# A change to a kernel

A Trainium2 kernel in raw Bass. Each change is traced through the code before it is run; then its result is given, and at the end why.

## The inputs

From the reference program:

~~~python
D_MODEL = 1024
BATCH = 1
SEQ = 512
DEPTH = 2
HEAD_DIM = 64
ROPE_THETA = 10000.0
Q_BLOCK = 128
A_HEADS = 8
A_KV_HEADS = 2
A_WINDOW = 128
B_HEADS = 4
IDX_HEADS = 4
IDX_DIM = 64
IDX_TOPK_MAX = 256
IDX_W_SCALE = (IDX_HEADS * IDX_DIM) ** -0.5
C_HEADS = 4
C_NOPE = 64
C_ROPE = 32
C_V = 64
C_Q_RANK = 256
C_KV_RANK = 128
A_Q = A_HEADS * HEAD_DIM
A_KV = A_KV_HEADS * HEAD_DIM
B_Q = B_HEADS * HEAD_DIM
B_KV = HEAD_DIM
IDX_Q = IDX_HEADS * IDX_DIM
IN_SPLITS = (A_Q, A_KV, A_KV, B_Q, B_KV, B_KV, IDX_Q, IDX_DIM, IDX_HEADS, C_Q_RANK, C_KV_RANK, C_ROPE)
IN_COLS = A_Q + 2 * A_KV + B_Q + 2 * B_KV + IDX_Q + IDX_DIM + IDX_HEADS + C_Q_RANK + C_KV_RANK + C_ROPE
MIX_WIDTH = A_HEADS * HEAD_DIM + B_HEADS * HEAD_DIM + C_HEADS * C_V
N_EXPERTS = 16
N_GROUPS = 4
EXPERTS_PER_GROUP = N_EXPERTS // N_GROUPS
TOP_K = 2
D_EXPERT = 256
DEEPNORM_ALPHA = (2 * DEPTH) ** 0.25
DEEPNORM_BETA = (8 * DEPTH) ** -0.25
LN_EPS = 1e-5
RMS_EPS = 1e-6
N_A_LAYERS = DEPTH // 2
def setup_inputs(seed=0):
    out = dict(first_inputs(seed))
    for name, value in second_inputs(seed + 1).items():
        if name != "x":
            out[name + "_2"] = value
    return out
def setup_inputs(seed=0):
    import zlib
    import numpy as np
    out = dict(_drawn_inputs(seed))
    spreads = {}
    factors = {'attn_sinks': 6.903, 'c_q_norm_g': 8.0, 'c_kv_norm_g': 8.0}
    for name, (base, spread) in spreads.items():
        noise = np.random.default_rng([zlib.crc32(name.encode()), seed]).standard_normal(out[name].shape)
        drawn = base * np.exp(spread * noise) if base else spread * noise
        out[name] = __import__('jax').numpy.asarray(drawn.astype(out[name].dtype))
    for name, factor in factors.items():
        out[name] = (out[name] * factor).astype(out[name].dtype)
    return out
~~~

## The kernel

This version passes the check below. Parts that the changes do not touch are left out, as marked.

~~~python
from contextlib import ExitStack
import numpy as np
import concourse.bass as bass
from concourse import mybir
F32, F32R, I32 = mybir.dt.float32, mybir.dt.float32r, mybir.dt.int32
ALU = mybir.AluOpType
ACT = mybir.ActivationFunctionType
AX = mybir.AxisListType
P, T, D, L = 128, 512, 1024, 2
KD = D // P
NT = T // P
HD = 64
ALPHA = float((2 * L) ** 0.25)
LN_EPS, RMS_EPS = 1e-5, 1e-6
TOPK = 128
E, TOKG = 16, 4
RING = 2
SLOT = 12 * P + 32
GK = 11
# ... lines 20 to 22 left out
J_ROPE, N_ROPE, J_UP, J_OUT, N_JOBS = 6, 11, 17, 18, 18 + 8
# ... lines 24 to 30 left out
C_IOTA, C_UPPER, C_ONES, C_COL = 0, SLOTS, SLOTS + P, SLOTS + 2 * P
C_THR, C_BASE, C_STEP, C_TILE = C_COL + NTILES, C_COL + NTILES + 3, C_COL + NTILES + 7, C_COL + NTILES + 11
C_COLS = C_TILE + 3
W_FULL, W_KR, W_VA, W_VB, W_UP, W_DOWN = KD * P, KD * 64, KD * P, KD * 68, 12 * P, GK * P
# ... lines 35 to 41 stand in the diff
def build_program(nc, a, out):
    keys_dram = [nc.dram_tensor(f"keys_scratch_{n}", (P, KD * T), F32R, kind="Internal").ap() for n in ("hi", "lo")]
    with ExitStack() as ctx:
        cursor = [(nc.sbuf_base + 63) // 64 * 64]
        def sb(name, shape, dt=F32):
            size = int(np.prod(shape[1:])) * 4
            t = nc.alloc_sbuf_tensor_at(name, shape, dt, offset=cursor[0])
            cursor[0] += (size + 31) // 32 * 32
            assert cursor[0] <= nc.sbuf_usable_end, name
            return t
        def flat(t):
            return t[:, :, :].rearrange("p k t -> p (k t)")
# ... lines 54 to 56 left out
        at_xs_hi = cursor[0]
        xs_hi = sb("xs_hi", [P, KD, T], F32R)
        at_xs_lo = cursor[0]
        xs_lo = sb("xs_lo", [P, KD, T], F32R)
        at_stage = cursor[0]
        stage = sb("w_stage", [P, RING, SLOT])
        at_w_hi = cursor[0]
        w_hi = sb("w_hi", [P, RING, SLOT], F32R)
        at_w_lo = cursor[0]
        w_lo = sb("w_lo", [P, RING, SLOT], F32R)
# ... lines 67 to 71 left out
        tmp = sb("tmp", [P, 2, T])
        at_rot = cursor[0]
# ... lines 74 to 80 left out
        tabs, tabc = sb("rope_tab", [P, 2, T]), sb("rope_tab_c", [P, T])
# ... lines 82 to 91 left out
        cs_hi, cs_lo = sb("c_hi", [P, 3, T], F32R), sb("c_lo", [P, 3, T], F32R)
        qc, kc, krope = sb("q_c", [P, 4, T]), sb("k_c", [P, 4, T]), sb("k_rope", [P, T])
        va, vb, vc = sb("v_a", [P, NT, P]), sb("v_b", [P, NT, 68]), sb("v_c", [P, NT, 256])
# ... lines 95 to 98 left out
        at_cfeat = region1 + N_ROPE * T * 4
        cursor[0] = at_cfeat
        rows_o = sb("rows_o", [P, 2, T])
        sums_a, nmax, sink_e, rinv = (sb(n, [P, 2, 8]) for n in ("prob_sums", "neg_max", "sink_exp", "inv_sums"))
        cursor[0] = region1
        y = sb("y", [P, KD, T])
        cursor[0] += 3 * 2048
        hh = sb("hidden", [P, T])
        cursor[0] = region1 + 18432
        sg = sb("silu", [P, T])
        cursor[0] = region1 + 28672
        region2 = cursor[0]
        hs_hi, hs_lo = sb("h_hi", [P, GK, T], F32R), sb("h_lo", [P, GK, T], F32R)
        cursor[0] = region1
        xg_hi, xg_lo = sb("x_slots_hi", [P, NTILES, D], F32R), sb("x_slots_lo", [P, NTILES, D], F32R)
        region_s = cursor[0]
        sel = sb("sel", [P, NT, SLOTS], F32R)
        cursor[0] = region_s
        selt = sb("sel_t", [P, NTILES, T], F32R)
        gu_stage = [sb("gate_up_stage1", [P, 4, 512])]
        dn_stage = [sb("down_stage0", [P, M_SLOT])]
        rt, pairs = sb("router_work", [P, 8, 64]), sb("router_pairs", [P, 2, 256])
        dc = sb("dispatch_consts", [P, C_COLS])
        gid = sb("group_of_tile", [P, 4], I32)
        g_hi, g_lo = sb("gates_hi", [P, NT * E], F32R), sb("gates_lo", [P, NT * E], F32R)
        def over(t, name, shape, dt=F32, at=0):
            cursor[0] = t + at
            return sb(name, shape, dt)
        gu_stage = [over(at_stage, "gate_up_stage0", [P, 4, 512])] + gu_stage
        dn_stage = dn_stage + [over(at_stage, "down_stage1", [P, M_SLOT], at=8192)]
        def staged(u):
            if u < 4:
                return gu_stage[u // 2][:, :, 256 * (u % 2):256 * (u % 2) + 256]
            return dn_stage[u - 4][:, :].rearrange("p (c n) -> p c n", c=4)
        def gate_or_up(st, i):
            return ps[:, st % 2, :].rearrange("p (f g n) -> p f g n", f=2, g=2)[:, :, i, :]
        def parts(t):
            return t[:, :].rearrange("p (c n) -> p c n", c=4)
        m_hi = [over(at_w_hi, f"moe_hi{i}", [P, M_SLOT], F32R, 4096 * i) for i in range(3)] + \
               [over(at_xs_hi, f"moe_hi{i}", [P, M_SLOT], F32R, 4096 * (i - 3)) for i in range(3, 6)]
        m_lo = [over(at_w_lo, f"moe_lo{i}", [P, M_SLOT], F32R, 4096 * i) for i in range(3)] + \
               [over(at_xs_lo, f"moe_lo{i}", [P, M_SLOT], F32R, 4096 * (i - 3)) for i in range(3, 6)]
        xt_hi, xt_lo = over(at_xs_hi, "x_rows_hi", [P, NT, D], F32R), over(at_xs_lo, "x_rows_lo", [P, NT, D], F32R)
        ht_hi, ht_lo = over(at_xs_hi, "h_turned_hi", [P, 2, 256], F32R, 12288), over(at_xs_lo, "h_turned_lo", [P, 2, 256], F32R, 12288)
        gt2 = over(at_sums, "gates_by_slot", [E, SLOTS])
        gates_t = over(at_rstd, "logits", [E, T])
        slot_row = over(at_rstd, "slot_row", [P, T])
        h_slot, sg_slot = over(at_tmp, "h_slot", [P, 2, 256]), over(at_rot, "silu_slot", [P, 2, 256])
        cursor[0] = region2
# ... lines 148 to 150 left out
        cursor[0] = region0
# ... lines 152 to 155 left out
        dprob_a, dprobt_a = sb("d_prob", [P, 3, 768]), sb("d_prob_t", [P, 768])
        dm_hi, dm_lo = sb("d_mix_hi", [P, 4, T], F32R), sb("d_mix_lo", [P, 4, T], F32R)
        region3 = cursor[0]
        ks_hi, ks_lo = sb("k_in_hi", [P, KD, T], F32R), sb("k_in_lo", [P, KD, T], F32R)
# ... lines 160 to 166 stand in the diff
        FOUR_LO = [w2_lo[:, 0, :], w2_lo[:, 1, :], w_lo[:, 0, 0:W_FULL], w_lo[:, 1, 0:W_FULL]]
        FOUR_BANKS = (0, 1, 5, 6, 7, 4)
# ... lines 169 to 174 stand in the diff
        w_landed = [sem(f"w_landed{s}") for s in range(RING)]
        w_hi_done = sem("w_hi_done")
        w_split = sem("w_split")
        acc_full = sem("acc_full")
        acc_free = [sem(f"acc_free{b}") for b in range(RING)]
# ... lines 180 to 187 left out
        act_copied, heads_ready, qc_ready = sem("act_copied"), sem("heads_ready"), sem("qc_ready")
# ... lines 189 to 192 left out
        ix_full, ix_relu, ix_used = sem("ix_full"), sem("ix_relu"), sem("ix_used")
# ... lines 194 to 236 left out
        COPIES = 12
# ... lines 238 to 276 left out
        BA, UD = list(batches()), [list(units_d(e)) for e in range(2)]
        UN = [dict(un, B=B, last=i == len(ba["units"]) - 1) for B, ba in enumerate(BA) for i, un in enumerate(ba["units"])]
        LAST = [n for n, un in enumerate(UN) if un["last"]]
        IX = [(qt, h) for qt in range(1, NT) for h in range(4)]
# ... lines 281 to 295 left out
        def _(sp):
            def load(jp, s, n, src):
                sp.wait_ge(w_split, 2 * jp + s + 1)
                sp.dma_start(stage[:, s, 0:n], src).then_inc(w_landed[s], 16)
            for s in range(2):
                half = slice(s * KD // 2, (s + 1) * KD // 2)
# ... lines 302 to 308 stand in the diff
                sp.dma_start(dst, src).then_inc(const_landed, 16)
            for l in range(L):
                j = l * JL
                def first_weights(i):
                    kind, n = FIRST[i]
                    src = {"head": lambda: one(a["w_in"], l * 15 + 4 + n), "c": lambda: one(a["w_in"], l * 15 + n),
                           "va": lambda: one(a["w_in"], l * 15 + 3), "vb": lambda: one(a["w_vb"], l),
                           "kr": lambda: one(a["w_kr"], l), "up": lambda: one(a["w_up"], l)}[kind]()
                    load(j + i // 2, i % 2, F_SIZE[kind], src)
# ... lines 318 to 322 left out
                sp.dma_start(flat(lng), one(a["ln"], l)).then_inc(layer_landed, 16)
# ... lines 324 to 328 left out
                sp.wait_ge(w_split, RING + 2 * (j + JL))
# ... lines 330 to 337 left out
                def gate_up_weights(st, i):
                    if st > 0:
                        sp.wait_ge(gu_lo, l * 4 * STEPS + 4 * (st - 1) + 2 * i + 2)
                    src = a["w_gu"][bass.ds(group_of(st // 4) * 16 + (l * 64 + st % 4 * 4), 4), :, 512 * i:512 * i + 512]
                    sp.dma_start(gu_stage[i][:, :, :], src.rearrange("c p n -> p c n")).then_inc(gu_landed[i], 16)
                def down_weights(st, i):
                    if st > 0:
                        sp.wait_ge((dn_lo, dn_lo_pool)[i], l * STEPS + st)
                    src = a["w_dn"][bass.ds(group_of(st // 4) * 8 + (l * 32 + 4 * i), 4), :, 256 * (st % 4):256 * (st % 4) + 256]
                    sp.dma_start(staged(4 + i), src.rearrange("c p n -> p c n")).then_inc(dn_landed[i], 16)
# ... lines 348 to 365 left out
            for name in SECOND:
# ... lines 367 to 377 left out
                elif name == "pool":
# ... lines 379 to 381 left out
                    sp.dma_start(flat(cnt), a["p_cnt"]).then_inc(late_landed, 16)
# ... lines 383 to 406 left out
        def _(pool):
# ... lines 408 to 421 left out
            for l in range(L):
                ahead = 4 if l > 0 else 2
                pool.wait_ge(w_split, RING + 2 * l * JL + ahead)
                for i in range(ahead, 18):
                    jp, s_, n = l * JL + i // 2, i % 2, F_SIZE[FIRST[i][0]]
                    pool.wait_ge(w_hi_done, 2 * jp + s_ + 1)
                    nc.gpsimd.tensor_tensor(w_lo[:, s_, 0:n], stage[:, s_, 0:n], w_hi[:, s_, 0:n].bitcast(F32), ALU.subtract)\
                        .then_inc(w_split, 1)
                    if i == 11:
                        hold(pool, kr_ready, l + 1)
                        pool.drain()
                        for h in range(4):
                            nc.gpsimd.tensor_copy(kc[64:96, h, :], krope[64:96, :]).then_inc(kr_copied, 1)
                        pool.drain()
                add_up(l * 16, x)
                hold(pool, w_split, RING + 2 * (l + 1) * JL)
# ... lines 438 to 443 left out
                for st in range(STEPS):
                    pool.wait_ge(dn_hi, 2 * (l * STEPS + st) + 2)
                    nc.gpsimd.tensor_tensor(m_lo[5][:, :], dn_stage[1][:, :], m_hi[5][:, :].bitcast(F32), ALU.subtract).then_inc(dn_lo_pool, 1)
# ... lines 447 to 453 left out
            for i, ms in enumerate(KEY_TILES):
                hold(pool, hk_split, ms[-1] + 1)
                for half, ahead, d in ((hs_hi, w2_hi, keys_dram[0]), (hs_lo, w2_lo, keys_dram[1])):
                    src = flat(ahead)[:, 0:3 * T] if i == 0 else flat(half)[:, (GK - KD + ms[0]) * T:(GK - KD + ms[-1] + 1) * T]
                    pool.dma_start(d[:, ms[0] * T:(ms[-1] + 1) * T], src).then_inc(hk_stored[i], 16)
# ... lines 459 to 462 left out
            for t, d in ((ks_hi, keys_dram[0]), (ks_lo, keys_dram[1])):
                pool.dma_start(flat(t), d).then_inc(hk_landed, 16)
            add_up(SQ["dilated"])
            hold(pool, place_free, L + 3)
            pool.dma_start(flat(mask_d), a["mask_d"]).then_inc(mask_landed, 16)
# ... lines 468 to 470 left out
        def _(pe):
            def three(o, lh, ll, rh, rl_, start, stop):
                pe.matmul(o, lh, rh, start=start, stop=False)
                pe.matmul(o, lh, rl_, start=False, stop=False)
                return pe.matmul(o, ll, rh, start=False, stop=stop)
# ... lines 476 to 692 left out
            def moe(l, c):
# ... lines 694 to 778 left out
                def back(m, tiles):
# ... lines 780 to 785 left out
                    if NTILES - 1 in tiles:
                        last.then_inc(acc_full, 1)
                pe.wait_ge(selt_ready, (l + 1) * NTILES)
                pe.wait_ge(ys_split, (l + 1) * NTILES - 1)
                for m in range(KD):
                    pe.wait_ge(acc_free[m % 2], c + 17 + m // 2 + 1)
# ... lines 792 to 800 left out
            for l in range(L):
                j, c = l * JL, l * AL
                def index_scores(n):
                    qt, h = IX[n]
                    if n == 0:
                        pe.wait_ge(heads_ready, l * N_ROPE + 3)
                        pe.wait_ge(act_copied, l * COPIES + 1)
                    if n == 1 and l > 0:
                        pe.wait_ge(acc_free[0], c + 4)
                    if n >= 2:
                        pe.wait_ge(ix_relu, l * len(IX) + n - 1)
                    r = slice(64 * (h % 2), 64 * (h % 2) + 64)
# ... lines 813 to 819 left out
                for i in range(2 if l == 0 else 4, 17):
                    late = {2: 2, 3: 2}.get(i // 2, 0) if l > 0 else 0
                    job(j + i // 2, i % 2, c + i // 2 - late, i % 2, xs_hi, xs_lo, M={"kr": 64, "vb": 68}.get(FIRST[i][0], P),
# ... lines 823 to 829 stand in the diff
                        stats(l, [sum2, sum1])
                    if i == 12:
                        spread(3 * l, [RB, MB])
                    for n in range(12):
# ... lines 834 to 858 stand in the diff
                pe.wait_ge(heads_ready, l * N_ROPE + N_ROPE)
                pe.wait_ge(ix_relu, l * len(IX) + len(IX))
                pe.wait_ge(act_copied, l * COPIES + COPIES)
                pe.wait_ge(qc_ready, l * 4 + 4)
# ... lines 863 to 884 left out
                pe.wait_ge(acc_free[1], c + 17)
# ... lines 886 to 898 left out
                last.then_inc(acc_full, 1)
# ... lines 900 to 959 left out
            def dilated():
                j, c = JS["dilated"], AS["dilated"]
                def two_pairs(p2):
                    n_rope, n_unit, n_v = L * N_ROPE + p2 * 12, L * UNITS + p2 * 16, p2 * 6
                    for e in range(2):
# ... lines 965 to 967 left out
                        for i in range(6):
                            hi, lo = (xs_hi, xs_lo) if i < 3 else (ks_hi, ks_lo)
# ... lines 970 to 1005 left out
        def _(act):
            copy = lambda o, i: nc.scalar.activation(o, i, ACT.Copy)
            def split(jp, s, n, free_at=None):
                act.wait_ge(w_landed[s], 16 * jp + 16)
                if free_at is not None:
                    act.wait_ge(acc_full, free_at)
                copy(w_hi[:, s, 0:n], stage[:, s, 0:n]).then_inc(w_hi_done, 1)
# ... lines 1013 to 1020 left out
            def take_x(name):
                for m in range(KD):
                    act.wait_ge(x_new, X_NEW[name] + m + 1)
                    t, hi = x[:, m, :], xs_hi[:, m, :]
                    if name == "dilated":
                        t, hi = by_class(t), by_class(hi, True)
# ... lines 1027 to 1051 left out
            def attend(l):
# ... lines 1053 to 1067 left out
                for n in range(N + 6):
# ... lines 1069 to 1076 left out
                    if n - 4 in LAST:
                        B = LAST.index(n - 4)
# ... lines 1079 to 1155 left out
            def moe(l):
                gu0, st0 = l * 4 * STEPS, l * STEPS
                def hi(st, u):
# ... lines 1159 to 1172 left out
                copy(g_hi[:, :], rt[:, 0, :]).then_inc(g_hi_done, 1)
                by_tile = lambda ap: ap.rearrange("p (a n) -> p a n", n=P)
                for k in range(KD):
                    b, at = 4 * (k % 2), slice(k * P, k * P + P)
                    act.wait_ge(xg_full, 4 * (l * KD + k) + 1)
                    copy(xg_hi[:, 0:NT, at], by_tile(ps[:, b, :])).then_inc(xg_by_act, 1)
                    act.wait_ge(xg_full, 4 * (l * KD + k) + 4)
                    copy(xg_lo[:, NT:NTILES, at], by_tile(ps[:, b + 3, 0:SLOTS - T])).then_inc(xg_by_act, 1)
# ... lines 1181 to 1183 left out
                copy(gt2[:, T:SLOTS], ps[0:E, 1, 0:SLOTS - T]).then_inc(gt_copied, 1)
                act.wait_ge(row_full, l + 1)
                copy(slot_row[:, :], ps[:, 3, :]).then_inc(row_copied, 1)
# ... lines 1187 to 1191 left out
                for st in range(STEPS):
                    act.wait_ge(ht_full, st0 + st + 1)
                    copy(ht_hi[:, st % 2, :], ps[:, 2 + st % 2, 0:256]).then_inc(ht_hi_done, 1)
                    if st + 2 < STEPS:
                        hi(st + 2, 0)
                        hi(st + 2, 1)
                    if st + 2 < STEPS:
                        hi(st + 2, 2)
                        hi(st + 2, 3)
                    if st + 1 < STEPS:
                        silu(st + 1)
                        hi(st + 1, 4)
                        hi(st + 1, 5)
                    if st % 4 == 3:
# ... lines 1206 to 1208 left out
                        copy(xg_hi[:, tile, :], ps[:, b:b + 2, :].rearrange("p b t -> p (b t)")).then_inc(ys_hi_done, 1)
            for m in range(KD):
                if m % 4 == 0:
                    act.wait_ge(x_landed[m // 4], 16)
# ... lines 1213 to 1219 stand in the diff
                act.preload_act_table(ACT.Exp)
                def index_relu(n):
                    qt, h = IX[n]
                    act.wait_ge(ix_full, l * len(IX) + n + 1)
                    if n >= 2:
                        act.wait_ge(ix_used, l * len(IX) + n - 1)
                    nc.scalar.activation(rl[:, n % 2, 0:(qt + 1) * P], ps[:, 6 + n % 2, 0:(qt + 1) * P], ACT.Relu,
                                         scale=1.0 / 16).then_inc(ix_relu, 1)
                for i in range(17):
                    kind, n = FIRST[i]
                    bank = FOUR_BANKS[i] if l > 0 and i < 6 else i % 2
                    if l > 0 and i == 0:
                        for q in (2, 3):
                            split(j + 2, q % 2, F_SIZE[FIRST[q + 2][0]], 2 * c + q + 1)
                    if l > 0 and i < 4:
# ... lines 1235 to 1242 stand in the diff
                        rotate(2 * c + i, i % 2, bank)
                    elif kind == "c":
                        act.wait_ge(acc_full, 2 * c + i + 1)
                        copy(cfeat[:, n, :], ps[:, bank, :]).then_inc(c_copied, 1)
                        act.drain().then_inc(acc_free[i % 2], 1)
                    elif kind in ("va", "vb"):
                        N = P if kind == "va" else 68
                        act.wait_ge(acc_full, 2 * c + i + 1)
                        copy(rot[0:N, i % 2, :], ps[0:N, bank, :]).then_inc(v_evacuated, 1)
                        act.drain().then_inc(acc_free[i % 2], 1)
                    for at, m, N, o, turned in ((4, 0, 68, vb, 6), (9, 1, P, va, 5)):
                        if i == at:
                            act.wait_ge(v_turned, 2 * l + m + 1)
                            copy(flat(o), ps[:, turned, 0:NT * N]).then_inc(act_copied, 1)
# ... lines 1257 to 1277 stand in the diff
                for m in range(KD):
                    if m < 6:
                        split(j + 10 + m // 2, m % 2, W_FULL, 2 * (c + 12) + m + 2)
                    act.wait_ge(acc_free[1 - m % 2], c + 14 + (m + 1) // 2)
                    square(l * 16 + m, m % 2, x[:, m:m + 1, :])
                layer_norm(2 * l + 1, 0)
                act.wait_ge(acc_full, 2 * c + 34)
                copy(gates_t[:, :], ps[0:E, 1, :]).then_inc(logits_copied, 1)
                act.drain().then_inc(acc_free[1], 1)
                act.wait_ge(logits_full, l + 1)
                nc.scalar.activation(rt[:, 1, :], ps[:, STAT, 0:NT * E], ACT.Tanh, scale=0.5).then_inc(r_tanh, 1)
                rows_high(l, 0)
                moe(l)
                for m in range(KD):
                    if m < 4:
                        split_first(j + JL, m, AHEAD[l][m])
                    act.wait_ge(acc_free[m % 2], c + 17 + m // 2 + 2)
# ... lines 1295 to 1299 left out
            def dense(name, after):
# ... lines 1301 to 1308 left out
                for g in range(2):
                    jg, c_g, n_g = j + 15 * g, c + 15 * g, 22 * n + GK * g
                    i0 = 2 - 2 * g
                    if name == "ffn2" and g == 0:
                        for ms in KEY_TILES:
                            silu_pair(jg + i0, c_g + i0, n_g + i0, W_FULL, W_FULL)
                            for m in ms:
                                act.wait_ge(hk_ready, m + 1)
                                copy(by_class(key_place(m)[0], True), by_class(y[:, m, :])).then_inc(hk_hi_done, 1)
# ... lines 1318 to 1382 left out
        def _(v):
            V = nc.vector
            tt, ts, stt = V.tensor_tensor, V.tensor_scalar, V.scalar_tensor_tensor
            def split(jp, s, n):
                v.wait_ge(w_hi_done, 2 * jp + s + 1)
                tt(w_lo[:, s, 0:n], stage[:, s, 0:n], w_hi[:, s, 0:n].bitcast(F32), ALU.subtract).then_inc(w_split, 1)
# ... lines 1389 to 1434 left out
            def low_part(name, m):
                v.wait_ge(xs_hi_done, 8 * FILL[name] + m + 1)
                t, hi, lo = x[:, m, :], xs_hi[:, m, :].bitcast(F32), xs_lo[:, m, :]
                if name == "dilated":
                    t, hi, lo = by_class(t), by_class(hi, True), by_class(lo, True)
                stt(lo, t, ngain[:, GAIN[name], m:m + 1], hi, ALU.mult, ALU.subtract).then_inc(xs_ready, 1)
            def attention_norm(n, f, n0):
# ... lines 1442 to 1450 left out
                for i in range(KD + 3):
# ... lines 1452 to 1456 left out
                    if i >= 3:
                        v.wait_ge(xs_hi_done, 8 * f + i - 2)
                        tt(xs_lo[:, i - 3, :], x[:, i - 3, :], xs_hi[:, i - 3, :].bitcast(F32), ALU.subtract).then_inc(xs_ready, 1)
            def layer_norm(n, f, src, n0, last=False):
# ... lines 1461 to 1467 left out
                for i in range(KD + lag):
                    if i < KD:
                        tt(norm_tile(i), src[:, i, :], ps[:, RB, :], ALU.mult).then_inc(tile_ready, 1)
                    if 1 <= i < KD - 1:
                        tt(src[:, i + 1, :], src[:, i + 1, :], ps[:, MB, :], ALU.add)
                    if i >= lag:
# ... lines 1474 to 1476 left out
                        else:
                            v.wait_ge(xs_hi_done, 8 * f + m + 1)
                            tt(xs_lo[:, m, :], x[:, m, :], xs_hi[:, m, :].bitcast(F32), ALU.subtract).then_inc(xs_ready, 1)
                    v.drain()
            def rope(a2, r, b, dst, cos, sin, bank=None):
                bank = b if bank is None else bank
                v.wait_ge(acc_full, a2 + 1)
                v.wait_ge(rot_ready, r + 1)
                tt(dst, ps[:, bank:bank + 1, :], cos, ALU.mult)
                tt(tmp[:, b:b + 1, :], rot[:, b:b + 1, :], sin, ALU.mult).then_inc(acc_free[b], 1)
                v.drain()
                tt(dst, dst, tmp[:, b:b + 1, :], ALU.add).then_inc(heads_ready, 1)
            def top_round(work):
                v.drain()
                V.max(max8[:, :], work)
                v.drain()
# ... lines 1493 to 1499 stand in the diff
                    ts(work, work, TAKEN * 0.99, MASKED, ALU.is_gt, ALU.mult)
                def mask_scores(n):
                    un = UN[n]
# ... lines 1503 to 1509 left out
                    if un["last"] and BA[un["B"]]["sinks"]:
                        s_ = un["B"] % 2
                        v.drain()
                        tt(sink_e[:, s_, :], nmax[:, s_, :], nsink[:, :], ALU.subtract).then_inc(sink_in, 1)
                def normalise(B):
                    ba, s_ = BA[B], B % 2
                    nh = len(ba["units"])
                    v.wait_ge(p_exp, c0 + LAST[B] + 1)
                    total = sums_a[:, s_, 0:nh]
# ... lines 1519 to 1528 left out
                    if ba["sinks"]:
                        o, src = (ap.rearrange("p (t h d) -> p t h d", t=4, h=2) for ap in (rows_o[:, s_, :], ps[:, 6 + s_, :]))
                        r = r.rearrange("p (h t) -> p t h", h=2).unsqueeze(3).to_broadcast([P, 4, 2, 64])
                    else:
                        o, src = (ap[:, 0:256].rearrange("p (h d) -> p h d", h=4) for ap in (rows_o[:, s_, :], ps[:, 6 + s_, :]))
                        r = r.unsqueeze(2).to_broadcast([P, 4, 64])
                    tt(o, src, r, ALU.mult).then_inc(rows_ready, 1)
# ... lines 1536 to 1715 left out
            def experts(l):
                gu0, st0 = l * 4 * STEPS, l * STEPS
                gate = rt[:, 4, 0:4 * NTILES]
                def lo(st, u):
# ... lines 1720 to 1749 left out
                for st in range(STEPS):
# ... lines 1751 to 1766 left out
                    if st % 4 == 3:
# ... lines 1768 to 1770 left out
                        tt(xg_lo[:, tile, :], ps[:, b:b + 2, :].rearrange("p b t -> p (b t)"), xg_hi[:, tile, :].bitcast(F32),
                           ALU.subtract).then_inc(ys_split, 1)
            def scale_gate(ap, bank=0):
                v.wait_ge(acc_full, 2 * ap + 1)
                tt(tmp[:, 0, :], ps[:, bank, :], rstd[:, :], ALU.mult).then_inc(acc_free[0], 1)
                v.drain().then_inc(gate_scaled, 1)
            def hidden(ap, n, k, bank=1):
                v.drain()
                v.wait_ge(acc_full, 2 * ap + 2)
                tt(hh[:, :], ps[:, bank, :], rstd[:, :], ALU.mult).then_inc(acc_free[1], 1)
# ... lines 1781 to 1787 left out
                tt(hs_lo[:, bass.ds(k, 1), :], h3, hs_hi[:, bass.ds(k, 1), :].bitcast(F32), ALU.subtract).then_inc(h_ready, 1)
            v.sem_inc(w_split, RING)
            for b in range(RING):
                v.sem_inc(acc_free[b], 1)
            v.sem_inc(place_free, 1)
            v.sem_inc(sq_used, 2)
            v.sem_inc(tile_ready, KD)
            for m in range(KD):
                v.wait_ge(xs_hi_done, m + 1)
# ... lines 1797 to 1803 stand in the diff
                ts(ngain[:, GAIN[name], :], ngain[:, GAIN[name], :], 0.5, None, ALU.mult)
            for l in range(L):
                j, c = l * JL, l * AL
                v.wait_ge(layer_landed, l * 48 + 48)
# ... lines 1808 to 1811 left out
                cos, sin = tabs[:, 0:1, :], tabs[:, 1:2, :]
                def index_sum(n):
                    qt, h = IX[n]
                    work, src, wcol = maskb[:, qt, 0:(qt + 1) * P], rl[:, n % 2, 0:(qt + 1) * P], vb[:, qt, 64 + h:65 + h]
                    if n == 0:
                        v.wait_ge(act_copied, l * COPIES + 1)
                        V.tensor_copy(maskb[:, 0, 0:P], mask_c[:, 3 * P:T])
                    v.drain()
                    v.wait_ge(ix_relu, l * len(IX) + n + 1)
                    if h == 0:
                        ts(work, src, wcol, None, ALU.mult).then_inc(ix_used, 1)
                    else:
                        stt(work, src, wcol, work, ALU.mult, ALU.add).then_inc(ix_used, 1)
                    if h == 3:
                        v.drain()
                        stt(work, mask_c[:, (3 - qt) * P:T], CAUSAL / MASKED, work, ALU.mult, ALU.add)
                rounds = [maskb[:, qt, 0:(qt + 1) * P] for qt in range(1, NT) for i in range(TOPK // 8)]
# ... lines 1829 to 1837 stand in the diff
                        rope(2 * c + i, l * N_ROPE + n_rope, i % 2, heads[:, n:n + 1, :], cos, sin,
                             FOUR_BANKS[i] if l > 0 and i < 6 else None)
                        n_rope += 1
                    elif kind == "c":
# ... lines 1842 to 1845 left out
                            tt(sum2[:, :], sum2[:, :], sq[:, 0, :], ALU.add)
                        if n == 2:
                            v.drain().then_inc(stat_in, 1)
# ... lines 1849 to 1855 stand in the diff
                        if 5 + n // 2 == i:
                            index_sum(n)
                    if i == 13:
                        v.wait_ge(rb_full, 3 * l + 1)
# ... lines 1860 to 1862 left out
                    if i == 14:
                        for n in range(3):
                            v.wait_ge(c_hi_done, 3 * l + n + 1)
                            tt(cs_lo[:, n, :], cfeat[:, n, :], cs_hi[:, n, :].bitcast(F32), ALU.subtract).then_inc(c_ready, 1)
# ... lines 1867 to 1880 stand in the diff
                    if m < 6:
                        split(j + 10 + m // 2, m % 2, W_FULL)
                    v.wait_ge(acc_full, 2 * (c + 12) + m + 2)
                    b = 1 - m % 2
                    stt(x[:, m, :], x[:, m, :], ALPHA, ps[:, b, :], ALU.mult, ALU.add).then_inc(acc_free[b], 1)
# ... lines 1886 to 1891 left out
                for m in range(KD):
                    if m < 4:
                        split_first(j + JL, m, AHEAD[l][m])
                    v.wait_ge(acc_full, 2 * c + 34 + m + 1)
                    stt(x[:, m, :], x[:, m, :], ALPHA, ps[:, m % 2, :], ALU.mult, ALU.add).then_inc(acc_free[m % 2], 1)
# ... lines 1897 to 1905 left out
            def residual(name, t, after):
# ... lines 1907 to 1909 left out
                def added(m):
                    tt(x[:, m, :], x[:, m, :], tmp[:, m % 2, :], ALU.add).then_inc(x_new if after else y_final, 1)
# ... lines 1912 to 2010 left out
            def keys_input(ms):
                for m in ms:
                    stt(y[:, m, :], x[:, m, :], ngain[:, GAIN["keys"], m:m + 1], rstd[:, :], ALU.mult, ALU.mult).then_inc(hk_ready, 1)
                for m in ms:
                    v.wait_ge(hk_hi_done, m + 1)
                    hi, lo = key_place(m)
# ... lines 2017 to 2027 left out
            for m in range(KD):
# ... lines 2029 to 2036 left out
                src = u0
                for i in range(g + 1):
                    dst = uw[:, i % 2, :]
                    v.drain()
                    tt(dst[:, 16:16 + T], src[:, 16:16 + T], src[:, 16 - (1 << i):16 + T - (1 << i)], ALU.add)
                    src = dst
# ... lines 2043 to 2097 left out
def first_constants():
# ... lines 2099 to 2102 left out
    tab = np.stack([np.cos(ang), np.sin(ang) * sign], axis=1)
    angc = rope_rows(row % 16, 32, pos)
    signc = np.where(row % 32 < 16, -1.0, 1.0).astype(np.float32)[:, None]
    tabc = np.where((row % 64 < 32)[:, None], np.cos(angc), np.sin(angc) * signc)
# ... lines 2107 to 2126 left out
    return dict(tab=f(tab).reshape(P, -1), tabc=f(tabc), mask_a=f(mask_a), mask_c=f(mask_c), tri=f(tri),
                ident=np.eye(P, dtype=np.float32), mask_d=f(mask_d).reshape(P, -1), dcol=f(dcol), p_cnt=f(cnt))
# ... lines 2129 to 2189 left out
    got = np.asarray(r.results[0]["out_hT"])
    return got.reshape(P, KD, T).transpose(2, 1, 0).reshape(1, T, D)
~~~

## The check

Each version is built for the chip and then run in the instruction-level simulator with its race detector on. The run must end, and the outputs must be finite and agree with the reference within bounds. A version can fail by a data race, a semaphore race, a deadlock, NaN or inf, wrong values, a read of memory that it has not written, or a refusal by the build. The simulator fills memory that was never written with NaN and refuses most reads of bytes that still belong to an earlier tile. The race detector takes semaphore waits and drains, with what follows from them, as order. Queue order serves between TensorE's matmuls and transposes, except in the row-tile case below; on another engine it does not order a compute instruction's write after an earlier compute instruction's read, whatever the distance. It also counts as data races, when nothing orders them, two engines on one PSUM bank and 32-partition quadrant, reads included; two matmuls from different row tiles of one tiling mode into one bank and quadrant; and two Pool instructions in which different Q7 cores both read or both write the same 16 partitions, the cores being counted from each operand's start partition. A wait on an engine's compute instruction covers its earlier compute instructions. Most reads of SBUF or PSUM bytes last written under another tensor's name are refused, padding included.

## Change 1, to the kernel above

~~~diff
--- before.py
+++ after.py
@@ -35,7 +35,7 @@
 FIRST = [("head", 8), ("head", 9), ("head", 10), ("vb", 0), ("c", 0), ("c", 1), ("c", 2), ("kr", 0), ("va", 0), ("head", 4),
          ("head", 0), ("head", 1), ("head", 2), ("head", 3), ("head", 5), ("head", 6), ("head", 7), ("up", 0)]
 F_SIZE = {"head": W_FULL, "c": W_FULL, "va": W_FULL, "vb": W_VB, "kr": W_KR, "up": W_UP}
-ROUNDS_EARLY = {6: 2, 7: 3, 8: 3, 9: 2, 10: 1, 11: 1, 12: 2, 13: 2, 14: 2, 15: 1, 16: 1}
+ROUNDS_EARLY = {6: 2, 7: 3, 8: 3, 9: 2, 10: 1, 11: 1, 12: 2, 13: 2}
 BATCHES = 12
 TWO_PI = (6.28125, 0.0019350051879882812, 3.019916050561733e-07)
 PI_BELOW = 3.1415925
@@ -160,7 +160,9 @@
         cursor[0] = region3
         yd = sb("y_dilated", [P, KD, T])
         w2_hi, w2_lo = sb("w_ahead_hi", [P, 2, W_FULL], F32R), sb("w_ahead_lo", [P, 2, W_FULL], F32R)
+        at_tail = cursor[0]
         dprobt_b = sb("d_prob_t1", [P, 768])
+        sinc = over(at_tail, "rope_sin_c", [P, T])
         dprob = [dprob_a[:, i, :] for i in range(3)] + [over(at_sums, "d_prob3", [P, 768], at=4096)[:, :]]
         dprobt = [dprobt_a[:, :], dprobt_b[:, :], over(at_tmp, "d_prob_t2", [P, 768])[:, :], over(at_rot, "d_prob_t3", [P, 768])[:, :]]
         FOUR_HI = [w2_hi[:, 0, :], w2_hi[:, 1, :], w_hi[:, 0, 0:W_FULL], w_hi[:, 1, 0:W_FULL]]
@@ -169,6 +171,7 @@
         AHEAD = [[F_SIZE[FIRST[q][0]] for q in range(4)], [W_FULL] * 4]
         ps = ctx.enter_context(nc.psum_tensor("ps", [P, 8, T], F32))
         STAT, RB, MB, CENTRE = 2, 3, 4, 0
+        UP_BANKS = (5, 6, 7, 3, 4, 1, 0, 5)
         sem = lambda name: ctx.enter_context(nc.semaphore(name))
         const_landed, layer_landed, late_landed = sem("const_landed"), sem("layer_landed"), sem("late_landed")
         mask_landed = sem("mask_landed")
@@ -302,7 +305,7 @@
                 sp.dma_start(x[:, half, :].rearrange("p k t -> p (k t)"),
                              a["xT"][:, half.start * T:half.stop * T]).then_inc(x_landed[s], 16)
                 load(0, s, W_FULL, a["w_in"][4 + FIRST[s][1]])
-            for dst, src in ((flat(tabs), a["tab"]), (tabc[:, :], a["tabc"]),
+            for dst, src in ((flat(tabs), a["tab"]), *((t[32 * q:32 * q + 32, :], a["tabc"][r:r + 32, :]) for t, r in ((tabc, 0), (sinc, 32)) for q in range(4)),
                              (mask_a[:, :], a["mask_a"]), (mask_c[:, :], a["mask_c"]), (tri[:, :], a["tri"]),
                              (ident[:, :], a["ident"]), (wr[:, :], a["w_router"]),
                              (rbias[:, :].rearrange("p (a n) -> p a n", a=1), a["rbias"].partition_broadcast(P)), (flat(ngain), a["ngain"])):
@@ -823,7 +826,7 @@
                         bank=FOUR_BANKS[i] if l > 0 and i < 6 else None)
                     if i == 4:
                         if l == 0:
-                            pe.wait_ge(const_landed, 144)
+                            pe.wait_ge(const_landed, 256)
                         turn(2 * l, 1, 68, 6)
                     if i == 9:
                         turn(2 * l + 1, 0, P, 5)
@@ -834,25 +837,30 @@
                         if 5 + n // 2 == i:
                             index_scores(n)
                 pe.wait_ge(w_split, 2 * (j + 8) + 2 + RING)
+                pe.wait_ge(ix_relu, l * len(IX) + len(IX))
+                pe.wait_ge(act_copied, l * COPIES + 2)
                 for i in range(4):
-                    pe.wait_ge(acc_free[(i + 1) % 2], c + 8 + (i + 1) // 2 + 1)
                     for k in range(2):
                         if i == 0:
                             pe.wait_ge(c_ready, l * 3 + k + 1)
-                        m = i * 2 * P + k * P
-                        last = three(ps[:, (i + 1) % 2, :], w_hi[:, 1, m:m + P], w_lo[:, 1, m:m + P],
-                                     cs_hi[:, k, :], cs_lo[:, k, :], k == 0, k == 1)
+                        hi, lo = (t[:, 1, 0:8 * P].rearrange("p (h k n) -> p h k n", h=4, k=2) for t in (w_hi, w_lo))
+                        hi, lo = (t[:, :, k, 64 + 32 * i:96 + 32 * i] if i < 2 else t[:, 2 * i - 4:2 * i - 2, k, 0:64] for t in (hi, lo))
+                        last = three(ps[:, UP_BANKS[i], :], hi, lo, cs_hi[:, k, :], cs_lo[:, k, :], k == 0, k == 1)
                     last.then_inc(acc_full, 1)
                 pe.wait_ge(c_ready, l * 3 + 3)
                 for i in range(2):
-                    pe.wait_ge(acc_free[(i + 1) % 2], c + 10 + (i + 1) // 2 + 1)
+                    if i == 1:
+                        pe.wait_ge(acc_free[1], c + 9)
                     m = 8 * P + i * P
-                    three(ps[:, (i + 1) % 2, :], w_hi[:, 1, m:m + P], w_lo[:, 1, m:m + P],
+                    three(ps[:, UP_BANKS[4 + i], :], w_hi[:, 1, m:m + P], w_lo[:, 1, m:m + P],
                           cs_hi[:, 2, :], cs_lo[:, 2, :], True, True).then_inc(acc_full, 1)
                 for i in range(2):
-                    pe.wait_ge(acc_free[(i + 1) % 2], c + 11 + (i + 1) // 2 + 1)
+                    if i == 0:
+                        pe.wait_ge(acc_free[0], c + 10)
+                    else:
+                        pe.wait_ge(qc_ready, l * 4 + 1)
                     for t in (2 * i, 2 * i + 1):
-                        last = three(ps[:, (i + 1) % 2, 256 * (t % 2):256 * (t % 2) + 256],
+                        last = three(ps[:, UP_BANKS[6 + i], 256 * (t % 2):256 * (t % 2) + 256],
                                      cs_hi[:, 2, t * P:t * P + P], cs_lo[:, 2, t * P:t * P + P],
                                      w_hi[:, 1, 10 * P:12 * P], w_lo[:, 1, 10 * P:12 * P], True, True)
                     last.then_inc(acc_full, 1)
@@ -1213,7 +1221,7 @@
                 copy(xs_hi[:, m, :], x[:, m, :]).then_inc(xs_hi_done, 1)
                 if m % 4 == 3:
                     split(0, m // 4, W_FULL)
-            act.wait_ge(const_landed, 144)
+            act.wait_ge(const_landed, 256)
             copy(wr_hi[:, :], wr[:, :]).then_inc(wr_hi_done, 1)
             for l in range(L):
                 j, c = l * JL, l * AL
@@ -1235,8 +1243,6 @@
                         pass
                     elif i + 2 < 18:
                         split(j + (i + 2) // 2, i % 2, F_SIZE[FIRST[i + 2][0]], 2 * c + i + 1)
-                    else:
-                        split(j + 9, 0, W_FULL, 2 * c + 17)
                     if l > 0 and i in (2, 3):
                         act.wait_ge(acc_free[i % 2], c + 2)
                     if kind == "head":
@@ -1257,21 +1263,21 @@
                     for n in range(12):
                         if 5 + n // 2 == i:
                             index_relu(n)
-                    if i == 13:
+                    if i == 14:
                         for n in range(3):
                             act.wait_ge(c_tile, 3 * l + n + 1)
                             copy(cs_hi[:, n, :], cfeat[:, n, :]).then_inc(c_hi_done, 1)
                 for i in range(4):
-                    act.wait_ge(acc_full, 2 * c + 18 + i)
-                    copy(qc[0:64, i, :], ps[0:64, (i + 1) % 2, :]).then_inc(act_copied, 1)
-                for i in range(2):
-                    act.wait_ge(acc_full, 2 * c + 22 + i)
-                    copy(kc[0:64, 2 * i, :], ps[0:64, (i + 1) % 2, :]).then_inc(act_copied, 1)
-                    copy(kc[0:64, 2 * i + 1, :], ps[64:128, (i + 1) % 2, :]).then_inc(act_copied, 1)
+                    to, h, bank = (qc, kc)[i // 2], 2 * (i % 2), UP_BANKS[2 + i]
+                    if i == 2:
+                        split(j + 9, 0, W_FULL, 2 * c + 17)
+                    act.wait_ge(acc_full, 2 * c + 20 + i)
+                    copy(to[0:64, h, :], ps[0:64, bank, :]).then_inc(act_copied, 1)
+                    copy(to[0:64, h + 1, :], ps[64:128, bank, :]).then_inc(act_copied, 1)
                     act.drain().then_inc(acc_free[(i + 1) % 2], 1)
                 for i in range(2):
                     act.wait_ge(acc_full, 2 * c + 24 + i)
-                    copy(vc[:, 2 * i:2 * i + 2, :].rearrange("p a b -> p (a b)"), ps[:, (i + 1) % 2, :]).then_inc(act_copied, 1)
+                    copy(vc[:, 2 * i:2 * i + 2, :].rearrange("p a b -> p (a b)"), ps[:, UP_BANKS[6 + i], :]).then_inc(act_copied, 1)
                     act.drain().then_inc(acc_free[(i + 1) % 2], 1)
                 split(j + 9, 1, W_FULL, 2 * c + 25)
                 attend(l)
@@ -1493,7 +1499,7 @@
                 V.match_replace(work, max8[:, :], work, TAKEN)
             def attend(l, rounds):
                 c0, N = l * UNITS, len(UN)
-                ROUND_UNITS = [n for n in range(32) if n % 16 in (0, 2, 4, 6, 8, 10, 12)] + list(range(32, 48, 2)) + [48, 50, 52, 53, 54, 56]
+                ROUND_UNITS = [n for n in range(32) if n % 2 == 0] + list(range(32, 48, 2)) + [48, 50, 52, 53, 54, 56]
                 assert len(ROUND_UNITS) == len(rounds)
                 def causal_top(qt):
                     work = maskb[:, qt, 0:(qt + 1) * P]
@@ -1797,7 +1803,7 @@
                 tt(xs_lo[:, m, :], x[:, m, :], xs_hi[:, m, :].bitcast(F32), ALU.subtract).then_inc(xs_ready, 1)
                 if m % 4 == 3:
                     split(0, m // 4, W_FULL)
-            v.wait_ge(const_landed, 144)
+            v.wait_ge(const_landed, 256)
             v.wait_ge(wr_hi_done, 1)
             tt(wr_lo[:, :], wr[:, :], wr_hi[:, :].bitcast(F32), ALU.subtract).then_inc(wr_ready, 1)
             for name in ("ffn0_out", "ffn1_out", "ffn2_out", "ffn3_out"):
@@ -1829,9 +1835,6 @@
                 early, n_rope = 0, 0
                 for i in range(17):
                     kind, n = FIRST[i]
-                    if i == 16:
-                        v.wait_ge(w_split, RING + 2 * (j + 9))
-                        split(j + 9, 0, W_FULL)
                     if i == 11:
                         norm_columns(3 * l, "c", l)
                     if kind == "head":
@@ -1849,7 +1852,7 @@
                     elif kind == "kr":
                         v.wait_ge(acc_full, 2 * c + i + 1)
                         tt(krope[64:96, :], ps[0:32, 1, :], tabc[0:32, :], ALU.mult)
-                        tt(tmp[64:96, 1, :], ps[32:64, 1, :], tabc[32:64, :], ALU.mult).then_inc(acc_free[1], 1)
+                        tt(tmp[64:96, 1, :], ps[32:64, 1, :], sinc[32:64, :], ALU.mult).then_inc(acc_free[1], 1)
                         v.drain()
                         tt(krope[64:96, :], krope[64:96, :], tmp[64:96, 1, :], ALU.add).then_inc(kr_ready, 1)
                     for n in range(12):
@@ -1867,14 +1870,18 @@
                     for _ in range(ROUNDS_EARLY.get(i, 0)):
                         top_round(rounds[early])
                         early += 1
-                for i in range(4):
-                    b = (i + 1) % 2
+                for i, (t, b) in enumerate(((tabc, 1), (sinc, 0))):
                     v.wait_ge(acc_full, 2 * c + 18 + i)
-                    v.wait_ge(act_copied, l * COPIES + 3 + i)
-                    tt(qc[64:96, i, :], ps[64:96, b, :], tabc[64:96, :], ALU.mult)
-                    tt(tmp[64:96, b, :], ps[96:128, b, :], tabc[96:128, :], ALU.mult).then_inc(acc_free[b], 1)
-                    v.drain()
-                    tt(qc[64:96, i, :], qc[64:96, i, :], tmp[64:96, b, :], ALU.add).then_inc(qc_ready, 1)
+                    tt(tmp[:, i, :], ps[:, UP_BANKS[i], :], t[:, :], ALU.mult).then_inc(acc_free[b], 1)
+                v.drain()
+                for h in range(4):
+                    r = slice(32 * h, 32 * h + 32)
+                    tt(qc[64:96, h, :], tmp[r, 0, :], tmp[r, 1, :], ALU.add).then_inc(qc_ready, 1)
+                v.wait_ge(w_split, RING + 2 * (j + 9))
+                split(j + 9, 0, W_FULL)
+                for _ in range(2):
+                    top_round(rounds[early])
+                    early += 1
                 split(j + 9, 1, W_FULL)
                 attend(l, rounds[early:])
                 for m in range(KD):
~~~

### Trace

1. Hunks, in order.
 - `ROUNDS_EARLY` loses the entries for 14, 15 and 16.
 - `sinc` [P,T] is laid over `dprobt_b` at `at_tail`.
 - `UP_BANKS = (5, 6, 7, 3, 4, 1, 0, 5)` is new.
 - Eight 32-row DMAs fill `tabc` and `sinc`. The waits on `const_landed` go from 144 to 256 (PE, ACT, DVE).
 - PE's up projection reorders its weight columns, uses the new banks, and changes its waits on `acc_free`, `ix_relu`, `act_copied` and `qc_ready`.
 - ACT moves `split(j + 9, 0)` later, copies `cfeat` at i == 14, and copies q/k from the new banks.
 - `ROUND_UNITS` grows. The DVE split of `j + 9` moves. The `kr` rope reads `sinc`.
 - DVE's q rope writes the whole of `tmp[:, 0, :]` and `tmp[:, 1, :]`, then adds per head into `qc[64:96, h, :]`.

2. Round counts. Old early sum: 2+3+3+2+1+1+2+2+2+1+1 = 20, and 48 − 20 = 28 = 7·2 + 8 + 6. New early sum: 2+3+3+2+1+1+2+2 = 16, plus two rounds after the split = 18, leaving 30. New `ROUND_UNITS`: 16 + 8 + 6 = 30. The assert holds.

3. Constants. The old tuple has 9 DMAs, 9·16 = 144. The new one has 1 + 8 + 7 = 16, so 256. Each wait takes the full total, so the Trainium skill's warning about intermediate DMA semaphore values does not bite. `tabc` rows 0–31 hold cos and 32–63 sin·sign (`row % 64 < 32`), and the angle depends on `row % 16`, so copies into all four groups are right. `kr` reads `tabc[0:32]` and `sinc[32:64]`, both written under their own names.

4. Space for `sinc`. It takes 2048 of the 3072 bytes of `dprobt_b`, so no top grows. Region 3 starts with 16384 (`yd`) + 8192 + 8192, and `at_tail` is `region3` + 32768, which is also the end of `ks_lo`. Whether a MoE tensor reaches that address between layers depends on omitted lines (region0 and what follows it). Nothing printed shows an overlap.

5. Weight columns. The old layout per head i is 128 columns for each k at `i*256 + k*128`: 0:64 nope, 64:96 rope, 96:128 rotated rope. The view `(h k n)` with i = 0 picks 64:96 of four heads, i = 1 picks 96:128, and i = 2, 3 pick 0:64 of two heads. Outputs are 128 rows each. DVE multiplies i = 0 by cos and i = 1 by sin. Head h sits at rows 32h to 32h+31, as `r` reads it. Values agree. Both SBUF inputs of the add start in the same quadrant, and each multiply has only one PSUM input.

6. Banks 5, 6, 7, 3, 4. Bank 5 was read by the copy of `va` (`act_copied` l·12+2). Banks 6 and 7 were read by the relus (`ix_relu` at 12) and the `vb` copy. Banks 3 and 4 carry RB and MB. DVE's i == 13 work precedes its `c_ready` increments at i == 14, and PE waits for `c_ready`, which covers DVE's earlier instructions. The last use of bank 5 waits for `qc_ready` l·4+1, which comes after a DVE drain that follows the read of bank 5. These close.

7. Does `tmp[:, 0, :]` have a pending reader when the new q rope writes it? `FIRST[16]` is ("head", 7), so DVE runs `rope` with b = 0:
 - `tt(dst, ps..., cos)`
 - `tt(tmp[:, 0:1, :], rot..., sin).then_inc(acc_free[0], 1)`
 - `v.drain()`
 - `tt(dst, dst, tmp[:, 0:1, :], ALU.add).then_inc(heads_ready, 1)`
 The last one reads `tmp[:, 0, :]` after the drain. In the rest of trip 16, the `for n in range(12)` test needs 5 + n//2 == 16 (maximum 10), i == 13 and i == 14 do not apply, and `ROUNDS_EARLY.get(16, 0)` is now 0. The former trip ran one `top_round`, which begins with `v.drain()`. The next DVE instructions are `v.wait_ge(acc_full, 2 * c + 18)` and `tt(tmp[:, 0, :], ps[:, 5, :], tabc[:, :], ALU.mult)`, a write of the same bytes. No drain stands between.

8. Can the `acc_full` wait supply the order? The value 2c+18 comes from PE's first up product. PE waits before it for `w_split` 2(j+8)+2+RING (Pool's low part of the "up" weights, which depends on ACT's `w_hi_done`), `ix_relu` (ACT), `act_copied` l·12+2 (ACT), and `c_ready` (DVE at i == 14, before the trip-16 add). None follows the add. `heads_ready` at the full count is awaited only after the up section. The `acc_free[0]` increment of trip 16 sits on the earlier multiply, and PE's up products 0 and 1 do not await it anyway. The add's read and the new write are ordered by queue position alone, which the check refuses on DVE for a write after an earlier read. For `tmp[:, 1, :]` the trip-15 read is covered by the drain inside trip 16's `rope`.

9. The `acc_free` waits. Before the up section `acc_free[1]` reaches c + 1 + 8 = c+9 with trip 15's rope. PE waits for c+9 ahead of product 5 into bank 1. ACT's new i = 0 copies follow `acc_full` 2c+20 and then increment `acc_free[1]`. Products 0 to 3 await no DVE work past i == 14, and nothing printed holds ACT for rope 15. So ACT's increment may stand in for rope 15's, letting product 5 write bank 1 while DVE still reads it. Likewise `acc_free[0]` at c+10 may be met by ACT's i = 1 drain in place of rope 16's. This is a second fault, later in program order.

10. Remaining places. DVE's split of `j + 9`, slot 0, follows a `w_split` wait at RING + 2(j+9), and ACT's high copy is made at its i == 2. That needs `acc_full` 2c+17, the landed DMA and, before them, ACT's waits for products 2 and 3, which do not await that split, so no cycle appears. ACT's copy count is 2 + 4·2 + 2 = 12 = `COPIES`.

11. Ranking. First met, in layer 0 and on every schedule, is the unordered DVE pair on `tmp[:, 0, :]`: trip 16's add reading it and the cos multiply overwriting it, with the drain gone together with the round at 16. The ambiguous `acc_free` waits come later. The forecast is a data race.

Verdict before the run: it fails with a data race (chance of passing: 5 in 100).

### Result

The version was refused by the build.

~~~text
AssertionError: matmul: the stationary operand (lhsT) lowers to [[3136, 128], [256, 4], [1, 32]], which must be a [K, M] pattern with exactly one free dimension (got 3 dims including the partition dim); slice or rearrange lhsT so its free dims merge (the compiler back end: "RHS AP can only have one free dimension")
  line 2195, in kernel: build_program(nc, args, out)
  line 473, in build_program: @block.tensor
  line 848, in _: last = three(ps[:, UP_BANKS[i], :], hi, lo, cs_hi[:, k, :], cs_lo[:, k, :], k == 0, k == 1)
  line 476, in three: pe.matmul(o, lh, rh, start=start, stop=False)
~~~

## Trying a fix

The message comes from the first up product: `hi` is `t[:, :, k, 64:96]` of `w_hi`, so `lhsT` has partition step 3136 (RING * SLOT = 2 * 1568), then four heads at step 256 and 32 columns at step 1. Head blocks 256 apart cannot merge with 32-column runs, and a stationary operand allows one free dimension. The change's `(h k n)` view set it off; i = 1 has the same form, and i = 2, 3 give [256, 2], [1, 64]. `lo` repeats each. A repair must give each stationary slice exactly one free dimension. Packing during the high and low splits does so and keeps the four 128-row products. Steps 7 and 9 also name an unordered `tmp` overwrite and late `acc_free` waits, mended here with a drain and earlier waits.

~~~diff
--- before.py
+++ after.py
@@ -173,4 +173,15 @@
         STAT, RB, MB, CENTRE = 2, 3, 4, 0
         UP_BANKS = (5, 6, 7, 3, 4, 1, 0, 5)
+        def up_views(t, packed):
+            u, views = t[:, 0:8 * P], []
+            for k in range(2):
+                if packed:
+                    r = u[:, 0:4 * P].rearrange("p (c k h n) -> p c k h n", c=2, k=2, h=4)[:, :, k, :, :]
+                    q = u[:, 4 * P:8 * P].rearrange("p (g k h n) -> p g k h n", g=2, k=2, h=2)[:, :, k, :, :]
+                else:
+                    r = u.rearrange("p (h k c n) -> p c k h n", h=4, k=2, c=4)[:, 2:4, k, :, :]
+                    q = u.rearrange("p (g h k n) -> p g h k n", g=2, h=2, k=2)[:, :, :, k, 0:64]
+                views += [r, q]
+            return views + [t[:, 8 * P:12 * P]]
         sem = lambda name: ctx.enter_context(nc.semaphore(name))
         const_landed, layer_landed, late_landed = sem("const_landed"), sem("layer_landed"), sem("late_landed")
@@ -429,6 +440,12 @@
                     jp, s_, n = l * JL + i // 2, i % 2, F_SIZE[FIRST[i][0]]
                     pool.wait_ge(w_hi_done, 2 * jp + s_ + 1)
-                    nc.gpsimd.tensor_tensor(w_lo[:, s_, 0:n], stage[:, s_, 0:n], w_hi[:, s_, 0:n].bitcast(F32), ALU.subtract)\
-                        .then_inc(w_split, 1)
+                    lo_, st_, hi_ = w_lo[:, s_, 0:n], stage[:, s_, 0:n], w_hi[:, s_, 0:n].bitcast(F32)
+                    if n == W_UP:
+                        trios = list(zip(up_views(lo_, True), up_views(st_, False), up_views(hi_, True)))
+                    else:
+                        trios = [(lo_, st_, hi_)]
+                    for o_, f_, g_ in trios:
+                        low = nc.gpsimd.tensor_tensor(o_, f_, g_, ALU.subtract)
+                    low.then_inc(w_split, 1)
                     if i == 11:
                         hold(pool, kr_ready, l + 1)
@@ -841,10 +858,12 @@
                 pe.wait_ge(act_copied, l * COPIES + 2)
                 for i in range(4):
+                    if i > 1:
+                        pe.wait_ge(acc_free[1 - i % 2], c + 7 + i)
                     for k in range(2):
                         if i == 0:
                             pe.wait_ge(c_ready, l * 3 + k + 1)
-                        hi, lo = (t[:, 1, 0:8 * P].rearrange("p (h k n) -> p h k n", h=4, k=2) for t in (w_hi, w_lo))
-                        hi, lo = (t[:, :, k, 64 + 32 * i:96 + 32 * i] if i < 2 else t[:, 2 * i - 4:2 * i - 2, k, 0:64] for t in (hi, lo))
-                        last = three(ps[:, UP_BANKS[i], :], hi, lo, cs_hi[:, k, :], cs_lo[:, k, :], k == 0, k == 1)
+                        m = i * 2 * P + k * P
+                        last = three(ps[:, UP_BANKS[i], :], w_hi[:, 1, m:m + P], w_lo[:, 1, m:m + P],
+                                     cs_hi[:, k, :], cs_lo[:, k, :], k == 0, k == 1)
                     last.then_inc(acc_full, 1)
                 pe.wait_ge(c_ready, l * 3 + 3)
@@ -1018,5 +1037,9 @@
                 if free_at is not None:
                     act.wait_ge(acc_full, free_at)
-                copy(w_hi[:, s, 0:n], stage[:, s, 0:n]).then_inc(w_hi_done, 1)
+                o_, f_ = w_hi[:, s, 0:n], stage[:, s, 0:n]
+                duos = list(zip(up_views(o_, True), up_views(f_, False))) if n == W_UP else [(o_, f_)]
+                for o_, f_ in duos:
+                    high = copy(o_, f_)
+                high.then_inc(w_hi_done, 1)
             def split_first(jp, q, n=W_FULL, free_at=None):
                 act.wait_ge(w_landed[q % 2], 16 * (jp + q // 2) + 16)
@@ -1871,4 +1894,5 @@
                         top_round(rounds[early])
                         early += 1
+                v.drain()
                 for i, (t, b) in enumerate(((tabc, 1), (sinc, 0))):
                     v.wait_ge(acc_full, 2 * c + 18 + i)
~~~

Each stationary slice is again 128 adjacent columns, and ACT and Pool fill it in five disjoint pieces with one increment each, so semaphore counts stay the same. The drain closes the `tmp` overwrite. Waits before products 2 and 3 put ACT's `acc_free` increments after ropes 15 and 16. No wait cycle appears. Remaining risks are the three-free-dimension views, the bytes under `sinc`, and left-out code in `attend` that depends on the later rounds. These leave a pass more likely than not. Chance of passing: 72 in 100.

The patched version read memory that it had not written, or went out of bounds.

~~~text
RuntimeError: Attempt to read data for sbuf tensor rope_sin_c_161 (id: 118) accessed memory that's potentially conflicting with
  - dispatch_consts_113 (line 48, 
~~~

### A second try, on top of the first

The build now succeeds, so the stationary-slice fault is gone and one that it hid shows. The message, cut after "(line 48,", says a read of `rope_sin_c` meets bytes of `dispatch_consts`. `sinc` lies at `at_tail`, over `dprobt_b`, and is filled once before the layer loop, but every layer's `kr` and q ropes read it. `dc` in the MoE region reaches those bytes, the gap that step 4 left open; what writes it is left out. Reloading `sinc` could likewise damage `dc`. One repair is to supply sines without that space. The original `tabc` holds both tables, so packing q rope columns as two heads per product, cosine then rotated part, matches its quadrants. Writing each 32-row product to quadrant h of `tmp` keeps the adds.

~~~diff
--- before.py
+++ after.py
@@ -161,7 +161,5 @@
         yd = sb("y_dilated", [P, KD, T])
         w2_hi, w2_lo = sb("w_ahead_hi", [P, 2, W_FULL], F32R), sb("w_ahead_lo", [P, 2, W_FULL], F32R)
-        at_tail = cursor[0]
         dprobt_b = sb("d_prob_t1", [P, 768])
-        sinc = over(at_tail, "rope_sin_c", [P, T])
         dprob = [dprob_a[:, i, :] for i in range(3)] + [over(at_sums, "d_prob3", [P, 768], at=4096)[:, :]]
         dprobt = [dprobt_a[:, :], dprobt_b[:, :], over(at_tmp, "d_prob_t2", [P, 768])[:, :], over(at_rot, "d_prob_t3", [P, 768])[:, :]]
@@ -177,8 +175,8 @@
             for k in range(2):
                 if packed:
-                    r = u[:, 0:4 * P].rearrange("p (c k h n) -> p c k h n", c=2, k=2, h=4)[:, :, k, :, :]
+                    r = u[:, 0:4 * P].rearrange("p (g k h n) -> p g k h n", g=2, k=2, h=2)[:, :, k, :, :]
                     q = u[:, 4 * P:8 * P].rearrange("p (g k h n) -> p g k h n", g=2, k=2, h=2)[:, :, k, :, :]
                 else:
-                    r = u.rearrange("p (h k c n) -> p c k h n", h=4, k=2, c=4)[:, 2:4, k, :, :]
+                    r = u.rearrange("p (g h k n) -> p g h k n", g=2, h=2, k=2)[:, :, :, k, 64:128]
                     q = u.rearrange("p (g h k n) -> p g h k n", g=2, h=2, k=2)[:, :, :, k, 0:64]
                 views += [r, q]
@@ -317,5 +315,5 @@
                              a["xT"][:, half.start * T:half.stop * T]).then_inc(x_landed[s], 16)
                 load(0, s, W_FULL, a["w_in"][4 + FIRST[s][1]])
-            for dst, src in ((flat(tabs), a["tab"]), *((t[32 * q:32 * q + 32, :], a["tabc"][r:r + 32, :]) for t, r in ((tabc, 0), (sinc, 32)) for q in range(4)),
+            for dst, src in ((flat(tabs), a["tab"]), (tabc[:, :], a["tabc"]),
                              (mask_a[:, :], a["mask_a"]), (mask_c[:, :], a["mask_c"]), (tri[:, :], a["tri"]),
                              (ident[:, :], a["ident"]), (wr[:, :], a["w_router"]),
@@ -844,5 +842,5 @@
                     if i == 4:
                         if l == 0:
-                            pe.wait_ge(const_landed, 256)
+                            pe.wait_ge(const_landed, 144)
                         turn(2 * l, 1, 68, 6)
                     if i == 9:
@@ -1245,5 +1243,5 @@
                 if m % 4 == 3:
                     split(0, m // 4, W_FULL)
-            act.wait_ge(const_landed, 256)
+            act.wait_ge(const_landed, 144)
             copy(wr_hi[:, :], wr[:, :]).then_inc(wr_hi_done, 1)
             for l in range(L):
@@ -1827,5 +1825,5 @@
                 if m % 4 == 3:
                     split(0, m // 4, W_FULL)
-            v.wait_ge(const_landed, 256)
+            v.wait_ge(const_landed, 144)
             v.wait_ge(wr_hi_done, 1)
             tt(wr_lo[:, :], wr[:, :], wr_hi[:, :].bitcast(F32), ALU.subtract).then_inc(wr_ready, 1)
@@ -1876,5 +1874,5 @@
                         v.wait_ge(acc_full, 2 * c + i + 1)
                         tt(krope[64:96, :], ps[0:32, 1, :], tabc[0:32, :], ALU.mult)
-                        tt(tmp[64:96, 1, :], ps[32:64, 1, :], sinc[32:64, :], ALU.mult).then_inc(acc_free[1], 1)
+                        tt(tmp[64:96, 1, :], ps[32:64, 1, :], tabc[32:64, :], ALU.mult).then_inc(acc_free[1], 1)
                         v.drain()
                         tt(krope[64:96, :], krope[64:96, :], tmp[64:96, 1, :], ALU.add).then_inc(kr_ready, 1)
@@ -1895,7 +1893,11 @@
                         early += 1
                 v.drain()
-                for i, (t, b) in enumerate(((tabc, 1), (sinc, 0))):
+                for i, b in enumerate((1, 0)):
                     v.wait_ge(acc_full, 2 * c + 18 + i)
-                    tt(tmp[:, i, :], ps[:, UP_BANKS[i], :], t[:, :], ALU.mult).then_inc(acc_free[b], 1)
+                    for h in (2 * i, 2 * i + 1):
+                        for part in range(2):
+                            at = 64 * (h % 2) + 32 * part
+                            turned = tt(tmp[32 * h:32 * h + 32, part, :], ps[at:at + 32, UP_BANKS[i], :], tabc[at:at + 32, :], ALU.mult)
+                    turned.then_inc(acc_free[b], 1)
                 v.drain()
                 for h in range(4):
~~~

With `sinc` gone, nine constant DMAs give 144 again. Each multiply takes PSUM and `tabc` from one quadrant, the form the `kr` rope uses; tmp quadrant h then holds both parts for head h. Each product still gives one `acc_free` increment, and the drains remain. Packing keeps 128 adjacent columns. The risk is a further hidden fault, likely in left-out `attend` code, and an order between engines that the first run ended too soon to show. Chance of passing: 77 in 100.

The patched version passed the check.

The pass confirms that the packed 128-column operands build and that the ropes no longer need `sinc`; the patched version was not run on a chip. It cures both refusals. It gives up the whole-row multiplies: eight 32-row ones replace two, so that with the four adds the q rope again takes twelve DVE instructions, as before the change. The new banks and the regrouped products stay. The drain and the earlier `acc_free` waits were not tested alone. That a reload "could likewise damage `dc`" was a guess at left-out lines.

## Why change 1 failed

Two rules matter here: one refused change 1, the other refused the first patch. The first is the build's: a stationary operand takes one free dimension after the partition dimension. The slices `m:m + P` that the change replaced met it, each being one run of 128 columns. The patch moves the regrouping into ACT's copies and Pool's subtracts, where an operand may have several free dimensions, so the same weights reach PE as one run.

The second is the check's: most reads of bytes last written under another tensor's name are refused. The version whose ropes read `tabc` in place of `sinc` passed. `sinc` lay on bytes that `dispatch_consts` wrote before a rope read them. A table that is loaded once before `for l in range(L)` and read in each layer needs bytes that nothing else writes in between, and a place over `dprobt_b` gives no such promise.

On a chip. The build refuses this version, so no program exists and nothing reaches a chip.

The trace in hindsight. Step 5 went wrong. It checked which weights the view `(h k n)` picks and closed with "Values agree", but that the slice was a legal stationary operand was assumed.

Step 4 compared `sinc` with `dprobt_b` and the end of `ks_lo`, saw that the MoE tensors were open, and went on with "Nothing printed shows an overlap". The overlap was real: once the operand was legal, the run stopped there.

Steps 7 and 8 found a missing order on `tmp[:, 0, :]`, but the build stops before any race check, so that race was not run. By the check's rule for non-TensorE queues it stands in the failing code. The patched version has a `v.drain()` before the q rope's multiplies.

Step 9's ambiguous `acc_free` waits were likewise not run. The patched version waits for the same counts already before products 2 and 3. ACT's first increment of each semaphore in the up section then follows the rope multiply that the count stands for.

Step 11 ranked a race first although a build refusal comes before any run.

To carry over. When a change feeds a matmul's stationary operand from a rearranged or sliced view, write out its [step, count] pairs and confirm the free dimensions merge into one, before tracing values or order. When it lays a tensor over another, list every writer of those bytes between the load and the last read, and treat a left-out one as an open risk.
